# A change to a kernel

A Trainium2 kernel in Tile for eight cores. Each change is traced through the code before it is run; then its result is given, and at the end why.

## The inputs

From the reference program:

~~~python
D_MODEL = 1024
BATCH = 1
SEQ = 1024
DEPTH = 1
GRID_W = 64
CTX_LEN = 256
CHUNK = 64
EPS = 1e-6
NEG_BIG = -1e30
ML_HEADS = 4
ML_QK = D_MODEL // 8
ML_V = D_MODEL // 4
GLA_HEADS = 4
GLA_QK = D_MODEL // 8
GLA_V = D_MODEL // 4
GLA_RANK = 16
GLA_TAU = 16.0
CONV_K = 3
N_GROUPS = 4
EXPERTS_PER_GROUP = 4
N_EXPERTS = N_GROUPS * EXPERTS_PER_GROUP
TOP_K = 2
D_EXPERT = D_MODEL // 2
MOE_BLOCK = 128
ML_QK_W = ML_HEADS * ML_QK
ML_V_W = ML_HEADS * ML_V
GLA_QK_W = GLA_HEADS * GLA_QK
GLA_V_W = GLA_HEADS * GLA_V
IN_SIZES = (ML_QK_W, ML_QK_W, ML_V_W, ML_V_W, 4 * ML_HEADS,
            GLA_QK_W, GLA_QK_W, GLA_V_W, GLA_V_W, 2 * GLA_RANK,
            D_MODEL, D_MODEL)
IN_WIDTH = sum(IN_SIZES)
kernel_name = 'hybrid_mlstm_gla_hmoe_dit'
_drawn_inputs = setup_float32
def setup_float32(seed: int = 0) -> dict:
    key = jax.random.key(0)
    ks = jax.random.split(key, 26)
    def nrm(k, shape, scale):
        return jax.random.normal(k, shape, jnp.float32) * scale
    L = DEPTH
    d = D_MODEL
    inv = d ** -0.5
    gate_offset = jnp.array([0.0, 3.0], jnp.float32)[None, None, :, None]
    return {
        'x': nrm(ks[0], (BATCH, SEQ, d), 1.0),
        'c': nrm(ks[1], (BATCH, d), 1.0),
        'ctx': nrm(ks[2], (BATCH, CTX_LEN, d), 1.0),
        'c_ctx': nrm(ks[3], (d,), 1.0),
        'w_mod': nrm(ks[4], (L, d, 6 * d), 0.5 * inv),
        'b_mod': nrm(ks[5], (L, 6 * d), 0.01),
        'g_norm1': 1.0 + nrm(ks[6], (L, d), 0.1),
        'w_in': nrm(ks[7], (L, d, IN_WIDTH), inv),
        'ml_conv': nrm(ks[8], (L, CONV_K, CONV_K, 2 * ML_QK_W), 1.0 / CONV_K),
        'ml_conv_b': nrm(ks[9], (L, 2 * ML_QK_W), 0.01),
        'b_mgate': (nrm(ks[10], (L, 2, 2, ML_HEADS), 0.1) + gate_offset).reshape(L, 4 * ML_HEADS),
        'ml_norm': 1.0 + nrm(ks[11], (L, ML_V_W), 0.1),
        'gla_w2': nrm(ks[12], (L, 2, GLA_RANK, GLA_QK_W), GLA_RANK ** -0.5),
        'gla_b2': nrm(ks[13], (L, 2, GLA_QK_W), 0.01),
        'gla_norm': 1.0 + nrm(ks[14], (L, GLA_V_W), 0.1),
        'w_proj_m': nrm(ks[15], (L, ML_V_W, d), ML_V_W ** -0.5),
        'w_proj_g': nrm(ks[16], (L, GLA_V_W, d), GLA_V_W ** -0.5),
        'w_out': nrm(ks[17], (L, d, d), inv),
        'g_norm2': 1.0 + nrm(ks[18], (L, d), 0.1),
        'w_grp': nrm(ks[19], (L, d, N_GROUPS), inv),
        'b_grp': nrm(ks[20], (L, N_GROUPS), 0.01),
        'w_rexp': nrm(ks[21], (L, d, N_EXPERTS), inv),
        'b_rexp': nrm(ks[22], (L, N_EXPERTS), 0.01),
        'w_up': nrm(ks[23], (L, N_EXPERTS, d, 2 * D_EXPERT), inv),
        'w_down': nrm(ks[24], (L, N_EXPERTS, D_EXPERT, d), D_EXPERT ** -0.5),
        'g_final': 1.0 + nrm(ks[25], (d,), 0.1),
    }
def setup_float32(seed=0):
    import zlib
    import numpy as np
    out = dict(_drawn_inputs(seed))
    spreads = {}
    factors = {'ctx': 4.483,
     'c_ctx': 6.714,
     'b_mod': 4.567,
     'ml_conv_b': 23.532,
     'ml_norm': 4.913,
     'gla_w2': 2.827,
     'gla_b2': 27.295,
     'gla_norm': 4.153,
     'b_grp': 36.402,
     'b_rexp': 33.886}
    for name, (base, spread) in spreads.items():
        noise = np.random.default_rng([zlib.crc32(name.encode()), seed]).standard_normal(out[name].shape)
        drawn = base * np.exp(spread * noise) if base else spread * noise
        out[name] = __import__('jax').numpy.asarray(drawn.astype(out[name].dtype))
    for name, factor in factors.items():
        out[name] = (out[name] * factor).astype(out[name].dtype)
    return out
def setup_inputs():
    return {k: jnp.asarray(v).astype(jnp.bfloat16) for k, v in setup_float32(0).items()}
~~~

## The kernel

This version passes the check below. Parts that the changes do not touch are left out, as marked.

~~~python
import math
import concourse.bass as bass
from concourse import mybir
from concourse.kernels.custom_comms.mesh import tile_mesh_allgather_device, tile_mesh_alltoall_device, tile_mesh_reducescatter_device
F32 = mybir.dt.float32
BF = mybir.dt.bfloat16
ACT = mybir.ActivationFunctionType
ALU = mybir.AluOpType
AX = mybir.AxisListType
ds = bass.ds
GROUPS = [list(range(8))]
EPS = 1e-6
QSCALE = 128.0 ** -0.5
# ... lines 14 to 16 left out
def kernel(tc, ins, outs):
    nc = tc.nc
    V, S, G, T, Y = nc.vector, nc.scalar, nc.gpsimd, nc.tensor, nc.sync
# ... lines 20 to 28 left out
    def bc(ap, n):
        return ap.unsqueeze(ap.ndim if hasattr(ap, "ndim") else len(ap.shape)).to_broadcast(list(ap.shape) + [n])
    from contextlib import ExitStack
    with ExitStack() as es:
        cst = es.enter_context(tc.sbuf_pool(name="cst", bufs=1))
        big = es.enter_context(tc.sbuf_pool(name="big", bufs=1))
        es1 = ExitStack()
        hw = es.enter_context(tc.sbuf_pool(name="hw", bufs=1))
        psA = es.enter_context(tc.psum_pool(name="psA", bufs=4))
        psB = es.enter_context(tc.psum_pool(name="psB", bufs=2))
        psC = es.enter_context(tc.psum_pool(name="psC", bufs=2))
        def pa(shape, dt=F32):
            return psA.tile(shape, dt, name="pa")
        def pb(shape, dt=F32):
            return psB.tile(shape, dt, name="pb")
        def pc(shape, dt=F32):
            return psC.tile(shape, dt, name="pc")
        early = es1.enter_context(tc.sbuf_pool(name="early", bufs=1))
# ... lines 47 to 55 left out
        S.dma_start(out=xc[:], in_=ins["ctx"][0][ds(pid * 32, 32), :])
# ... lines 57 to 59 left out
        S.dma_start(out=rows[16:24, :], in_=ins["g_norm1"][0, :].rearrange("(k p) -> k p", p=128))
        cb = ins["ml_conv_b"][0, :].rearrange("(j n) -> j n", j=2)
        cw = ins["ml_conv"][0].rearrange("a b n -> (a b) n")
        G.dma_start(out=rows[30:32, :], in_=cb[:, ds(hd * 128, 128)])
        G.dma_start(out=rows[32:41, :], in_=cw[:, ds(hd * 128, 128)])
        G.dma_start(out=rows[41:50, :], in_=cw[:, ds(hd * 128 + 512, 128)])
        G.dma_start(out=rows[50:52, :], in_=ins["gla_b2"][0][:, ds(hd * 128, 128)])
# ... lines 67 to 96 left out
        def late_loads():
            S.copy(out=wout[0:1, 0, 0:1], in_=vsb[0:1, 4, 0:1])
            Y.dma_start(out=wout[:], in_=ins["w_out"][0].rearrange("(k p) n -> p k n", p=128))
            Y.dma_start(out=wr[:, :, 0:4], in_=ins["w_grp"][0].rearrange("(k p) n -> p k n", p=128))
            Y.dma_start(out=wr[:, :, 4:20], in_=ins["w_rexp"][0].rearrange("(k p) n -> p k n", p=128))
            Y.dma_start(out=br[:, 0:4], in_=ins["b_grp"][0:1, :].to_broadcast([128, 4]))
            Y.dma_start(out=br[:, 4:20], in_=ins["b_rexp"][0:1, :].to_broadcast([128, 16]))
            Y.dma_start(out=g2b[:], in_=ins["g_norm2"][0:1, :].to_broadcast([128, 1024]))
            Y.dma_start(out=gfb[:], in_=ins["g_final"][:].unsqueeze(0).to_broadcast([128, 1024]))
            Y.dma_start(out=ydram[:, :].rearrange("(p c) (a d) -> p (c a) d", p=128, d=256), in_=zrow[:].unsqueeze(1).to_broadcast([128, 32, 256]))
            for g_ in range(4):
                Y.dma_start(out=wdn[:, g_, :, :], in_=dn_src[g_, ds(jx, 1), ds(hf, 1), :, :, :].squeeze(1).squeeze(0))
# ... lines 109 to 111 left out
        G.affine_select(out=idf[:], in_=onesf[:], pattern=[[1, 128]], compare_op=ALU.is_equal, fill=0.0, base=0, channel_multiplier=-1)
        idb = cst.tile([128, 128], BF, name="idb")
        V.tensor_copy(out=idb[:], in_=idf[:])
# ... lines 115 to 119 left out
        G.affine_select(out=utri[:], in_=oneb[:], pattern=[[1, 128]], compare_op=ALU.is_gt, fill=0.0, base=0, channel_multiplier=-1)
# ... lines 121 to 132 left out
        pcols = pb([128, 64], BF)
        T.transpose(pcols[:, 0:52], rows[:, :], idb[0:52, 0:52])
        cols = cst.tile([128, 64], F32, name="cols")
        V.tensor_copy(out=cols[:, 0:52], in_=pcols[:, 0:52])
        cth = cst.tile([128, 16], F32, name="cth")
        S.activation(out=cth[:], in_=cols[:, 0:16], func=ACT.Tanh, scale=0.5)
        V.scalar_tensor_tensor(out=cth[:], in0=cth[:], scalar=1.0, in1=cols[:, 0:16], op0=ALU.add, op1=ALU.mult)
        cs = cst.tile([128, 2, 8], BF, name="cs")
        V.tensor_scalar(out=cs[:].rearrange("p a b -> p (a b)"), in0=cth[:], scalar1=0.5, scalar2=None, op0=ALU.mult)
# ... lines 142 to 146 left out
        V.scalar_tensor_tensor(out=xn[:], in0=xo[:], scalar=1.0, in1=xo[:], op0=ALU.mult, op1=ALU.mult, accum_out=ss[:, 0:1])
        V.scalar_tensor_tensor(out=cn[:], in0=xc[:], scalar=1.0, in1=xc[:], op0=ALU.mult, op1=ALU.mult, accum_out=ss[0:32, 1:2])
# ... lines 149 to 152 left out
        pt = pa([128, 8, 128], BF)
        for k in range(8):
            T.transpose(pt[:, k, :], xn[:, k * 128:(k + 1) * 128], idb[:])
        V.tensor_copy(out=hsend[:, :, 0:128], in_=pt[:])
        pt = pa([128, 8, 32], BF)
        for k in range(8):
            T.transpose(pt[:, k, :], cn[:, k * 128:(k + 1) * 128], idb[0:32, 0:32])
        V.tensor_copy(out=hsend[:, :, 128:160], in_=pt[:])
        hT0 = early.tile([128, 8, 8, 160], BF, name="hT0")
        tile_mesh_allgather_device(tc, hT0[:].rearrange("p r k t -> p r (k t)"), hsend[:].rearrange("p k t -> p (k t)"), "R p f -> S p R f", replica_groups=GROUPS, stream="h")
        def mod_part(wm, nv):
            pm = pb([128, 2, 2])
# ... lines 165 to 171 left out
        V.tensor_tensor(out=mine1[:], in0=pm[:], in1=bc(cols[:, 24:26], 2), op=ALU.add)
# ... lines 173 to 175 left out
        for v in range(2):
            V.tensor_copy(out=sh1[:, v, :].rearrange("p (r b) -> p r b", b=2), in_=ev1[:, 0:4, :].rearrange("p r (b v) -> p r b v", v=2)[:, :, :, v])
            V.scalar_tensor_tensor(out=A1[:, v, :].rearrange("p (r b) -> p r b", b=2), in0=ev1[:, 4:8, :].rearrange("p r (b v) -> p r b v", v=2)[:, :, :, v],
                                   scalar=1.0, in1=cols[:, 16:24].rearrange("p (r b) -> p r b", b=2), op0=ALU.add, op1=ALU.mult)
        hT = hw.tile([128, 8, 1280], BF, name="hT")
        for k in range(8):
            ox, ix = hT[:, k, 256:1280].rearrange("p (r t) -> p r t", t=128), hT0[:, :, k, 0:128]
            oc, ic = hT[:, k, 0:256].rearrange("p (r t) -> p r t", t=32), hT0[:, :, k, 128:160]
            V.tensor_scalar(out=ox, in0=ix, scalar1=A1[:, 0, k:k + 1], scalar2=sh1[:, 0, k:k + 1], op0=ALU.mult, op1=ALU.add)
            S.activation(out=oc, in_=ic, func=ACT.Identity, scale=A1[:, 1, k:k + 1], bias=sh1[:, 1, k:k + 1])
        dbg("hT", hT[:])
        V.tensor_copy(out=W[0:1, 0, 256:257], in_=hT0[0:1, 0, 0, 0:1])
        load_W2()
        mine2 = cst.tile([128, 2, 2], F32, name="mine2")
        ev2 = cst.tile([128, 8, 4], F32, name="ev2")
        SEG = [(0, 256), (256, 512), (768, 512)]
        vsb = big.tile([128, 10, 260], BF, name="vsb")
        G.memset(vsb[:, :, 256:260], 1.0)
        gate = big.tile([128, 8, 256], BF, name="gate")
        pay = big.tile([128, 8, 512], BF, name="pay")
        rcv = big.tile([128, 8, 512], BF, name="rcv")
        hss = cst.tile([128, 2, 8], F32, name="hss")
        wmod2 = pay[:].rearrange("p c n -> p (c n)").rearrange("p (a k n) -> p a k n", a=2, k=8)
        for p in range(2):
            Y.dma_start(out=wmod2[:, p, :, :], in_=wm_src[:, :, ds(pid * 256 + (p + 1) * 2048, 256)])
        def mod2():
            for p in range(2):
                pm = mod_part(wmod2[:, p, :, :], 1)
                V.tensor_tensor(out=mine2[:, p, :], in0=pm[:, :, 0], in1=cols[:, 26 + 2 * p:28 + 2 * p], op=ALU.add)
        es1.close()
        def proj_T(lhs, si):
            s0, sn = SEG[si]
            pt = pa([128, 512])
            for k in range(8):
                l = lhs(k)
                T.matmul(pt[0:l.shape[-1], 0:sn], lhsT=l, rhs=hT[:, k, s0:s0 + sn], start=(k == 0), stop=(k == 7))
            return pt
        def proj_vo(c):
            pt = pa([128, 512])
            n = 256 if c < 2 else 512
            for k in range(8):
                T.matmul(pt[:, 0:n], lhsT=hT[:, k, c * 128:(c + 1) * 128], rhs=W[:, k, 256:256 + n], start=(k == 0), stop=(k == 7))
            S.copy(out=vsb[:, c, 0:256], in_=pt[:, 0:256])
            return pt
        def proj_mg(c):
            pt = pa([128, 512])
            for k in range(8):
                T.matmul(pt[:, 0:256], lhsT=hT[:, k, (c + 2) * 128:(c + 3) * 128], rhs=W[:, k, 800:1056], start=(k == 0), stop=(k == 7))
            S.activation(out=pay[:, c, 256:512], in_=pt[:, 0:256], func=ACT.Tanh, scale=0.5)
        wpm = hT[:].rearrange("p k t -> p (k t)")[:, 0:8192].rearrange("p (k n) -> p k n", n=1024)
        wpg = W[:].rearrange("p k t -> p (k t)")[:, 0:8192].rearrange("p (k n) -> p k n", n=1024)
# ... lines 227 to 235 stand in the diff
            y = aw.tile([128, 256], BF, name="yrow")
            V.scalar_tensor_tensor(out=y[:], in0=h, scalar=hss[:, 1, c:c + 1], in1=gate[:, c, :], op0=ALU.mult, op1=ALU.mult)
            return y
        def fin_send(c, y):
            pt = pb([128, 2, 128], BF)
            for b in range(2):
                T.transpose(pt[:, b, :], y[:, b * 128:(b + 1) * 128], idb[:])
# ... lines 243 to 257 stand in the diff
            with ar as ar, aw as aw:
                nrm = ar.tile([128, 256], BF, name="nrm")
                Y.dma_start(out=nrm[:], in_=ins["ml_norm"][0:1, ds(hd * 256, 256)].to_broadcast([128, 256]))
                for r, off in enumerate([0, 8, 4, 12]):
                    V.tensor_copy(out=wx[:, :, 32 * r:32 * r + 1], in_=W[:, :, ds(hd + 768 + off, 1)])
                nrh = ar.tile([128, 256], BF, name="nrh")
                V.tensor_scalar(out=nrh[:], in0=nrm[:], scalar1=0.5, scalar2=None, op0=ALU.mult)
                qkx = [qkp[:, j, 0:1188].rearrange("p (r c) -> p r c", c=66) for j in range(2)]
                qkc = qkp[:, 1, 1188:1446]
                dgs = ar.tile([128, 18, 128], BF, name="dgs")
                for i in range(18):
                    V.tensor_scalar(out=dgs[:, i, :], in0=idb[:], scalar1=cols[:, 32 + i:33 + i], scalar2=None, op0=ALU.mult)
                gi = ar.tile([33, 1280], F32, name="gi")
                lf = ar.tile([33, 1280], F32, name="lf")
                af = ar.tile([33, 1280], F32, name="af")
                Fc = ar.tile([33, 1280], F32, name="Fc")
                M = ar.tile([33, 1280], F32, name="M")
                R = ar.tile([97, 1280], F32, name="R")
                for t_ in (gi, lf, af, R):
                    G.memset(t_[:], 0.0)
                def scan_pos(s0, sn):
                    return (256 - s0 - sn) if s0 < 256 else (256 + 1280 - s0 - sn)
                def bview(row, s0, sn):
                    p0 = scan_pos(s0, sn)
                    return row[32:33, p0:p0 + sn][:, ::-1]
                for si, (s0, sn) in enumerate(SEG):
                    pt = proj_T(lambda k: wx[:, k, :], si)
                    V.tensor_scalar(out=gi[0:1, s0:s0 + sn], in0=pt[0:1, 0:sn], scalar1=bg[0:1, :], scalar2=None, op0=ALU.add)
                    V.tensor_scalar(out=bview(gi, s0, sn), in0=pt[32:33, 0:sn], scalar1=bg[32:33, :], scalar2=None, op0=ALU.add)
                    S.activation(out=af[0:1, s0:s0 + sn], in_=pt[64:65, 0:sn], func=ACT.Abs, bias=bg[64:65, :])
                    S.activation(out=bview(af, s0, sn), in_=pt[96:97, 0:sn], func=ACT.Abs, bias=bg[96:97, :])
                    V.tensor_scalar(out=lf[0:1, s0:s0 + sn], in0=pt[64:65, 0:sn], scalar1=bg[64:65, :], scalar2=0.0, op0=ALU.add, op1=ALU.min)
                    V.tensor_scalar(out=bview(lf, s0, sn), in0=pt[96:97, 0:sn], scalar1=bg[96:97, :], scalar2=0.0, op0=ALU.add, op1=ALU.min)
                S.activation(out=af[:], in_=af[:], func=ACT.Exp, scale=-1.0)
                S.activation(out=af[:], in_=af[:], func=ACT.Ln, bias=1.0)
                V.tensor_tensor_scan(Fc[:], lf[:], af[:], 0.0, ALU.add, ALU.subtract)
                g = gi
                V.tensor_tensor(out=g[:], in0=gi[:], in1=Fc[:], op=ALU.subtract)
                V.tensor_tensor_scan(M[:], g[:], g[:], NEG, ALU.max, ALU.max)
                wu = lf
                V.tensor_tensor(out=wu[:].rearrange("p (c t) -> p c t", t=128), in0=g[:].rearrange("p (c t) -> p c t", t=128),
                                in1=M[:].rearrange("p (c t) -> p c t", t=128)[:, :, 127:128].to_broadcast([33, 10, 128]), op=ALU.subtract)
                enm = af
                V.tensor_tensor(out=enm[:], in0=Fc[:], in1=M[:], op=ALU.add)
                V.tensor_scalar(out=enm[:], in0=enm[:], scalar1=-88.0, scalar2=None, op0=ALU.max)
                G.tensor_copy(out=R[0:1, :], in_=g[0:1, :])
                for s0, sn in ((0, 256), (256, 1024)):
                    V.tensor_copy(out=R[32:33, s0:s0 + sn], in_=bview(g, s0, sn))
                S.activation(out=R[64:65, :], in_=wu[0:1, :], func=ACT.Exp)
                for s0, sn in ((0, 256), (256, 1024)):
                    S.activation(out=R[96:97, s0:s0 + sn], in_=bview(wu, s0, sn), func=ACT.Exp)
                S.activation(out=Fc[0:1, :], in_=enm[0:1, :], func=ACT.Exp, scale=-1.0)
                for s0, sn in ((0, 256), (256, 1024)):
                    S.activation(out=Fc[32:33, s0:s0 + sn], in_=bview(enm, s0, sn), func=ACT.Exp, scale=-1.0)
# ... lines 312 to 318 left out
                qk = ar.tile([128, 2, 1280], BF, name="qk")
                for j in range(2):
                    for si, (s0, sn) in enumerate(SEG):
                        if si == 0 and j == 0:
                            continue
                        pt = pa([128, 512])
                        if si == 0:
                            for dx in range(3):
                                T.matmul(pt[:, 0:256], lhsT=dgs[:, j * 9 + 3 + dx, :], rhs=qkc[:, dx:dx + 256], start=(dx == 0), stop=(dx == 2))
                        else:
                            r0 = 8 * (si - 1)
                            for dy in range(3):
                                for dx in range(3):
                                    i = dy * 3 + dx
                                    T.matmul(pt[:].rearrange("p (r c) -> p r c", c=64), lhsT=dgs[:, j * 9 + i, :], rhs=qkx[j][:, r0 + dy:r0 + dy + 8, dx:dx + 64], start=(i == 0), stop=(i == 8))
                        S.activation(out=qk[:, j, s0:s0 + sn], in_=pt[:, 0:sn], func=ACT.Silu, bias=cols[:, 30 + j:31 + j])
                colt = {nm: ar.tile([128, 2, 10], F32, name="col" + nm) for nm in ("g", "wu", "enm")}
                for q in range(3):
                    cc_ = range(4 * q, min(4 * q + 4, 10))
                    pt = pa([128, 4, 97])
                    for i, c in enumerate(cc_):
                        T.transpose(pt[:, i, :], R[:, c * 128:(c + 1) * 128], idf[0:97, 0:97])
                    for nm, r0 in (("g", 0), ("wu", 64)):
                        for d in range(2):
                            V.tensor_copy(out=colt[nm][:, d, 4 * q:4 * q + len(cc_)], in_=pt[:, 0:len(cc_), r0 + 32 * d])
                pt = pa([128, 10, 33])
                for c in range(10):
                    T.transpose(pt[:, c, :], Fc[:, c * 128:(c + 1) * 128], idf[0:33, 0:33])
                for d in range(2):
                    V.tensor_copy(out=colt["enm"][:, d, :], in_=pt[:, :, 32 * d])
                lnq = ar.tile([128, 1], F32, name="lnq")
                G.memset(lnq[:], math.log(QSCALE))
                ends = ar.tile([128, 2, 10], F32, name="ends")
                prev = ar.tile([128, 2, 10], F32, name="prev")
                dec = ar.tile([128, 2, 10], F32, name="dec")
                D = ar.tile([128, 2, 8, 128], BF, name="D")
                wq = ar.tile([128, 2, 8, 128], BF, name="wq")
                for d in range(2):
                    r = 32 * d
                    e = 127 if d == 0 else 0
                    pts = []
                    for si, (s0, sn) in enumerate(SEG):
                        pt = pa([128, 512])
                        T.matmul(pt[:, 0:sn], lhsT=onesf[r:r + 1, :], rhs=(M[0:1, s0:s0 + sn] if d == 0 else bview(M, s0, sn)), start=True, stop=True)
                        pts.append(pt)
                        V.tensor_copy(out=ends[:, d, s0 // 128:(s0 + sn) // 128], in_=pt[:, 0:sn].rearrange("p (c t) -> p c t", t=128)[:, :, e])
                    if d == 0:
                        V.tensor_copy(out=prev[:, 0, 1:10], in_=ends[:, 0, 0:9])
                        V.tensor_copy(out=prev[:, 0, 0:1], in_=ends[:, 0, 0:1])
                    else:
                        V.tensor_copy(out=prev[:, 1, 0:9], in_=ends[:, 1, 1:10])
                        V.tensor_copy(out=prev[:, 1, 9:10], in_=ends[:, 1, 0:1])
                        V.tensor_copy(out=prev[:, 1, 1:2], in_=ends[:, 1, 1:2])
                    V.tensor_tensor(out=dec[:, d, :], in0=prev[:, d, :], in1=ends[:, d, :], op=ALU.subtract)
                    for hf in range(2):
                        ps3 = pts[1 + hf][:].rearrange("p (c t) -> p c t", t=128)
                        aD = aw.tile([128, 4, 128], F32, name="aD")
                        V.tensor_tensor(out=aD[:], in0=bc(colt["g"][:, d, 2 + 4 * hf:6 + 4 * hf], 128), in1=ps3, op=ALU.subtract)
                        sg_ = 1 if d == 0 else -1
                        G.affine_select(out=aD[:], in_=aD[:], pattern=[[0, 4], [sg_, 128]], compare_op=ALU.is_ge, fill=NEG, base=0, channel_multiplier=-sg_)
                        S.activation(out=D[:, d, 4 * hf:4 * hf + 4, :], in_=aD[:], func=ACT.Exp)
                        aW = aw.tile([128, 4, 128], F32, name="aW")
                        V.tensor_tensor(out=aW[:], in0=bc(prev[:, d, 2 + 4 * hf:6 + 4 * hf], 128), in1=ps3, op=ALU.subtract)
                        S.activation(out=wq[:, d, 4 * hf:4 * hf + 4, :], in_=aW[:], func=ACT.Exp, bias=lnq[:])
                S.activation(out=dec[:], in_=dec[:], func=ACT.Exp)
                dbg("ml_qk", qk[:])
                kw = ar.tile([128, 2, 10, 128], BF, name="kw")
                for (c0, cn) in ((0, 2), (2, 8)):
                    pt = pb([128, 8, 128], BF)
                    for c in range(cn):
                        T.transpose(pt[:, c, :], qk[:, 1, (c0 + c) * 128:(c0 + c + 1) * 128], idb[:])
                    for d in range(2):
                        V.tensor_tensor(out=kw[:, d, c0:c0 + cn, :], in0=pt[:, 0:cn, :], in1=bc(colt["wu"][:, d, c0:c0 + cn], 128), op=ALU.mult)
# ... lines 392 to 403 stand in the diff
                        V.scalar_tensor_tensor(out=gate[:, c - 2, :], in0=tg[:], scalar=1.0, in1=nrh[:], op0=ALU.add, op1=ALU.mult)
# ... lines 405 to 411 stand in the diff
                        T.matmul(pt[:], lhsT=kw[:, d, j, :], rhs=vsb[:, j, 0:257], start=True, stop=True)
                        if i == 0:
                            V.tensor_copy(out=Cs[:, d, :], in_=pt[:])
                        else:
# ... lines 416 to 450 stand in the diff
            ar = tc.sbuf_pool(name="garm", bufs=1)
            aw = tc.sbuf_pool(name="garmw", bufs=3)
            with ar as ar, aw as aw:
                nrm = ar.tile([128, 256], BF, name="gnrm")
                Y.dma_start(out=nrm[:], in_=ins["gla_norm"][0:1, ds(hd * 256, 256)].to_broadcast([128, 256]))
                w2p = ar.tile([32, 2, 128], BF, name="w2p")
                G.memset(w2p[:], 0.0)
                for d in range(2):
                    Y.dma_start(out=w2p[16 * d:16 * d + 16, d, :], in_=ins["gla_w2"][0, d][:, ds(hd * 128, 128)])
                lrT = ar.tile([32, 1280], BF, name="lrT")
                for si, (s0, sn) in enumerate(SEG):
                    pt = proj_T(lambda k: W[:, k, 768:800], si)
                    S.copy(out=lrT[:, s0:s0 + sn], in_=pt[0:32, 0:sn])
                nrh = ar.tile([128, 256], BF, name="nrh")
                V.tensor_scalar(out=nrh[:], in0=nrm[:], scalar1=0.5, scalar2=None, op0=ALU.mult)
                ob = ar.tile([128, 128], BF, name="ob")
                G.memset(ob[:], 1.0)
                bdm = ar.tile([128, 4, 32], BF, name="bdm")
                G.affine_select(out=bdm[:], in_=ob[:].rearrange("p (a b) -> p a b", b=32), pattern=[[-32, 4], [0, 32]], compare_op=ALU.is_ge, fill=0.0, base=0, channel_multiplier=1)
                G.affine_select(out=bdm[:], in_=bdm[:], pattern=[[32, 4], [0, 32]], compare_op=ALU.is_ge, fill=0.0, base=31, channel_multiplier=-1)
                msk = ar.tile([128, 2, 128], BF, name="msk")
                bflat = bdm[:].rearrange("p a b -> p (a b)")
                G.affine_select(out=msk[:, 0, :], in_=bflat, pattern=[[1, 128]], compare_op=ALU.is_ge, fill=0.0, base=0, channel_multiplier=-1)
                G.affine_select(out=msk[:, 1, :], in_=bflat, pattern=[[-1, 128]], compare_op=ALU.is_ge, fill=0.0, base=0, channel_multiplier=1)
                rmask = ar.tile([128, 2, 4, 128], BF, name="rmask")
                G.memset(rmask[:], 1.0)
                G.memset(rmask[:, 0, :, 0:1], 0.0)
                G.memset(rmask[:, 1, :, 127:128], 0.0)
                qt = ar.tile([128, 2, 8, 128], BF, name="qt")
                qh = ar.tile([128, 2, 8, 128], BF, name="qh")
                kh = ar.tile([128, 2, 8, 128], BF, name="kh")
                qo = ar.tile([128, 2, 8, 128], BF, name="qo")
                kk = ar.tile([128, 2, 3, 8, 128], BF, name="kk")
                G.memset(kk[:], 0.0)
                G.memset(qo[:], 0.0)
                kn = ar.tile([128, 2, 10, 128], BF, name="kn")
                dec = ar.tile([128, 2, 10], F32, name="gdec")
                b = ar.tile([128, 1280], F32, name="gb")
                qkf = qkp[:].rearrange("p a b -> p (a b)")
                qs = qkf[:, 0:1024].rearrange("p (c t) -> p c t", t=128)
                ks = qkf[:, 1024:2304].rearrange("p (c t) -> p c t", t=128)
                I16 = 1.0 / 16
                mns, abs_ = [], []
                for d in range(2):
                    mn = aw.tile([128, 1280], F32, name="mn", tag="f", bufs=4)
                    ab = aw.tile([128, 1280], F32, name="ab", tag="f", bufs=4)
                    mns.append(mn)
                    abs_.append(ab)
                    for (s0, sn) in SEG:
                        pt = pa([128, 512])
                        T.matmul(pt[:, 0:sn], lhsT=w2p[:, d, :], rhs=lrT[:, s0:s0 + sn], start=True, stop=True)
                        S.activation(out=ab[:, s0:s0 + sn], in_=pt[:, 0:sn], func=ACT.Abs, bias=cols[:, 50 + d:51 + d])
                        V.tensor_scalar(out=mn[:, s0:s0 + sn], in0=pt[:, 0:sn], scalar1=cols[:, 50 + d:51 + d], scalar2=0.0, op0=ALU.add, op1=ALU.min)
                    S.activation(out=ab[:], in_=ab[:], func=ACT.Exp, scale=-1.0)
                onec = ar.tile([128, 1], F32, name="onec")
                S.activation(out=onec[:], in_=abs_[1][:, 0:1], func=ACT.Copy, scale=0.0, bias=1.0)
                for d in range(2):
                    S.activation(out=abs_[d][:], in_=abs_[d][:], func=ACT.Ln, bias=onec[:])
                for si in (1, 2):
                    pt = proj_T(lambda k: W[:, k, 0:128], si)
                    S.activation(out=qs[:, 4 * si - 4:4 * si, :], in_=pt[:].rearrange("p (c t) -> p c t", t=128), func=ACT.Copy, scale=QSCALE)
# ... lines 512 to 514 left out
                for c in range(10):
                    pt = proj_vo(c)
                    if c == 4:
                        late_loads()
                    if c == 8:
                        mod2()
                    if c >= 2:
                        tg = aw.tile([128, 256], BF, name="gtg")
                        S.activation(out=tg[:], in_=pt[:, 256:512], func=ACT.Tanh, scale=0.5)
                        V.scalar_tensor_tensor(out=tg[:], in0=tg[:], scalar=1.0, in1=pt[:, 256:512], op0=ALU.add, op1=ALU.mult)
                        G.tensor_tensor(out=gate[:, c - 2, :], in0=tg[:], in1=nrh[:], op=ALU.mult)
                for d in range(2):
                    mn, ab = mns[d], abs_[d]
                    V.tensor_tensor(out=mn[:], in0=mn[:], in1=ab[:], op=ALU.subtract)
                    for (s0, sn) in SEG:
                        rm = rmask[:, d, 0:sn // 128, :].rearrange("p a b -> p (a b)")
                        if d == 0:
                            V.tensor_tensor_scan(b[:, s0:s0 + sn], rm, mn[:, s0:s0 + sn], 0.0, ALU.mult, ALU.add)
                        else:
                            V.tensor_tensor_scan(b[:, s0:s0 + sn][:, ::-1], rm[:, ::-1], mn[:, s0:s0 + sn][:, ::-1], 0.0, ALU.mult, ALU.add)
                    dbg("gla_b%d" % d, b[:])
                    b3 = b[:].rearrange("p (c t) -> p c t", t=128)
                    bx = b3[:, 2:10, :]
                    e = 127 if d == 0 else 0
                    S.activation(out=dec[:, d, :], in_=b3[:, :, e], func=ACT.Exp, scale=I16)
                    E = aw.tile([128, 8, 128], BF, name="E", tag="h", bufs=3)
                    S.activation(out=E[:], in_=bx, func=ACT.Exp, scale=I16)
                    V.tensor_tensor(out=qt[:, d, :, :], in0=qs, in1=E[:], op=ALU.mult)
                    t1 = aw.tile([128, 10, 128], F32, name="t1", tag="f", bufs=4)
                    V.tensor_tensor(out=t1[:], in0=b3[:, :, e:e + 1].to_broadcast([128, 10, 128]), in1=b3, op=ALU.subtract)
                    Ek = aw.tile([128, 10, 128], BF, name="Ek", tag="h", bufs=3)
                    S.activation(out=Ek[:], in_=t1[:], func=ACT.Exp, scale=I16)
                    V.tensor_tensor(out=Ek[:], in0=Ek[:], in1=ks, op=ALU.mult)
                    for (c0, cn) in ((0, 2), (2, 8)):
                        pt = pb([128, 8, 128], BF)
                        for c in range(cn):
                            T.transpose(pt[:, c, :], Ek[:, c0 + c, :], idb[:])
                        S.copy(out=kn[:, d, c0:c0 + cn, :], in_=pt[:, 0:cn, :])
                    mid = 15 if d == 0 else 16
                    bs = b[:, 256:1280].rearrange("p (u t) -> p u t", t=32)
                    t2 = aw.tile([128, 8, 128], F32, name="t2", tag="f", bufs=4)
                    t2f = t2[:].rearrange("p a b -> p (a b)")
                    V.tensor_tensor(out=t2f.rearrange("p (u t) -> p u t", t=32), in0=bs, in1=bs[:, :, mid:mid + 1].to_broadcast([128, 32, 32]), op=ALU.subtract)
                    V.tensor_scalar(out=t2f, in0=t2f, scalar1=640.0, scalar2=-640.0, op0=ALU.min, op1=ALU.max)
                    E1 = aw.tile([128, 8, 128], BF, name="E1", tag="h", bufs=3)
                    S.activation(out=E1[:], in_=t2[:], func=ACT.Exp, scale=I16)
                    V.tensor_tensor(out=qh[:, d, :, :], in0=qs, in1=E1[:], op=ALU.mult)
                    E2 = aw.tile([128, 8, 128], BF, name="E2", tag="h", bufs=3)
                    S.activation(out=E2[:], in_=t2[:], func=ACT.Exp, scale=-I16)
                    V.tensor_tensor(out=kh[:, d, :, :], in0=ks[:, 2:10, :], in1=E2[:], op=ALU.mult)
                    for n in range(3):
                        if d == 0:
                            ts, rc, k0, k1 = n + 1, 32 * (n + 1) - 1, 0, 32 * (n + 1)
                        else:
# ... lines 569 to 581 stand in the diff
                Cb = ar.tile([128, 2, 8, 256], BF, name="gCb")
                orders = [list(range(10)), [1, 0] + list(range(9, 1, -1))]
                Cs = ar.tile([128, 2, 256], F32, name="gCs")
                for i in range(9):
                    for d in range(2):
                        j, nx = orders[d][i], orders[d][i + 1]
                        pt = pc([128, 257])
                        T.matmul(pt[:, 0:256], lhsT=kn[:, d, j, :], rhs=vsb[:, j, 0:256], start=True, stop=True)
                        if i == 0:
                            V.tensor_copy(out=Cs[:, d, :], in_=pt[:, 0:256])
                        else:
                            V.scalar_tensor_tensor(out=Cs[:, d, :], in0=Cs[:, d, :], scalar=dec[:, d, j:j + 1], in1=pt[:, 0:256], op0=ALU.mult, op1=ALU.add)
                        if nx >= 2:
                            S.copy(out=Cb[:, d, nx - 2, :], in_=Cs[:, d, :])
                    if i < 8:
                        proj_mg(i)
                load_proj()
                def scores(c):
                    sd = pa([128, 2, 128])
                    for d in range(2):
                        T.matmul(sd[:, d, :], lhsT=kh[:, d, c, :], rhs=qh[:, d, c, :], start=True, stop=True)
                    so = pb([128, 128])
                    for ts in range(4):
                        o = so[:, 32 * ts:32 * ts + 32]
                        mms = []
                        if ts >= 1:
                            mms.append((0, ts - 1))
                        if ts <= 2:
                            mms.append((1, ts))
                        for i, (d, n) in enumerate(mms):
                            T.matmul(o, lhsT=kk[:, d, n, c, :], rhs=qo[:, d, c, 32 * ts:32 * ts + 32], start=(i == 0), stop=(i == len(mms) - 1))
                    pm_ = aw.tile([128, 2, 128], F32, name="pm_")
                    V.tensor_tensor(out=pm_[:], in0=sd[:], in1=msk[:], op=ALU.mult)
                    V.tensor_tensor(out=pm_[:, 0, :], in0=pm_[:, 0, :], in1=so[:], op=ALU.add)
                    P = aw.tile([128, 128], BF, name="gP")
                    G.tensor_tensor(out=P[:], in0=pm_[:, 0, :], in1=pm_[:, 1, :], op=ALU.add)
                    return P
                Ps = {0: scores(0)}
                def stage_h(c):
                    if c < 7:
                        Ps[c + 1] = scores(c + 1)
                    nm = pa([128, 256])
                    T.matmul(nm[:], lhsT=Ps[c][:], rhs=vsb[:, 2 + c, 0:256], start=True, stop=False)
                    T.matmul(nm[:], lhsT=qt[:, 0, c, :], rhs=Cb[:, 0, c, :], start=False, stop=False)
                    T.matmul(nm[:], lhsT=qt[:, 1, c, :], rhs=Cb[:, 1, c, :], start=False, stop=True)
                    return nm[:]
                out_loop(stage_h, aw)
        ccm = tc.collective(replica_groups=GROUPS, shared_outs=[rcv[:], ev2[:]], sems=2)
        cca = ccm.__enter__()
        with tc.If(pid < 4) as cmp:
            mlstm()
        with cmp.Else():
            gla()
        post = es.enter_context(tc.sbuf_pool(name="post", bufs=1))
        wk = es.enter_context(tc.sbuf_pool(name="wk2", bufs=2))
        dbg("pay", pay[:])
        inc = cca.remote_dma_broadcast_einops(rcv[:], pay[:], remote_sem=cca.sems[0], rearrange="R P S F -> S P R F")
# ... lines 639 to 643 left out
        V.tensor_copy(out=wup[0:1, :, 0, :].rearrange("p g (s c) -> p g s c", s=2)[:, :, :, 0], in_=rcv[0:1, 0, 0:8].rearrange("p (g s) -> p g s", s=2))
# ... lines 645 to 647 left out
        def transpose_rows(src, dst, nblk):
            for b0 in range(0, nblk, 8):
                pt = pb([128, 8, 128], BF)
# ... lines 651 to 655 left out
        for n in range(2):
            o = slice(n * 512, (n + 1) * 512)
            p1 = pa([128, 512])
            for k in range(8):
                T.matmul(p1[:], lhsT=rcv[:, k // 2, (k % 2) * 128:(k % 2 + 1) * 128], rhs=wpm[:, k, o], start=(k == 0), stop=(k == 7))
            p2 = pa([128, 512])
# ... lines 662 to 669 left out
        V.tensor_copy(out=ev2b[:], in_=ev2[:])
        gt1h = gate[:].rearrange("p a b -> p (a b)")[:, 0:1024]
        sh2b = vsb[:].rearrange("p a b -> p (a b)")[:, 0:1024]
        A2b = vsb[:].rearrange("p a b -> p (a b)")[:, 1024:2048]
        gt2b = gate[:].rearrange("p a b -> p (a b)")[:, 1024:2048]
        for which, (p, r0, dst) in enumerate([(0, 0, gt1h), (0, 4, sh2b), (1, 0, A2b), (1, 4, gt2b)]):
            for half in range(2):
                pt = pa([128, 512])
                for kk in range(4):
                    k = half * 4 + kk
                    col = ev2b[:, r0 + k // 2, p * 2 + k % 2:p * 2 + k % 2 + 1]
                    T.matmul(pt[:, kk * 128:(kk + 1) * 128], lhsT=col.to_broadcast([128, 128]), rhs=idb[:], start=True, stop=True)
                o = dst[:, half * 512:(half + 1) * 512]
                if which == 0:
                    S.activation(out=o, in_=pt[:], func=ACT.Copy, scale=0.5)
# ... lines 685 to 699 left out
        for n in range(2):
            o = slice(n * 512, (n + 1) * 512)
            p1 = pa([128, 512])
# ... lines 703 to 709 left out
        V.tensor_tensor(out=st2[:, 2:3], in0=st2[:, 0:1], in1=st2[:, 1:2], op=ALU.add)
        V.tensor_scalar(out=st2[:, 2:3], in0=st2[:, 2:3], scalar1=1.0 / 1024, scalar2=EPS, op0=ALU.mult, op1=ALU.add)
        G.tensor_tensor(out=st2[:, 3:4], in0=st2[:, 2:3], in1=mhalf[:, 0:1], op=ALU.pow)
        h2 = post.tile([128, 1024], BF, name="h2", tag="h2")
        for n in range(2):
            o = slice(n * 512, (n + 1) * 512)
# ... lines 716 to 723 left out
        plg = pb([128, 20])
# ... lines 725 to 727 left out
        V.tensor_tensor(out=lg[:], in0=plg[:], in1=br[:], op=ALU.add)
# ... lines 729 to 734 left out
        V.tensor_reduce(out=gm, in_=lg[:, 0:4], axis=AX.X, op=ALU.max)
        V.tensor_scalar(out=eg, in0=lg[:, 0:4], scalar1=gm, scalar2=None, op0=ALU.subtract)
        ohg = rt[:, 8:12]
        V.tensor_scalar(out=ohg, in0=eg, scalar1=0.0, scalar2=None, op0=ALU.is_ge)
        S.activation(out=eg, in_=eg, func=ACT.Exp, accum_out=gs)
        V.tensor_tensor(out=ohg, in0=ohg, in1=desc4[:, 0:4], op=ALU.mult)
        V.tensor_reduce(out=rt[:, 2:3], in_=ohg, axis=AX.X, op=ALU.max)
        V.tensor_scalar(out=ohg, in0=ohg, scalar1=rt[:, 2:3], scalar2=None, op0=ALU.is_equal)
        off = rt[:, 12:16]
        V.tensor_scalar(out=off, in0=ohg, scalar1=1e30, scalar2=-1e30, op0=ALU.mult, op1=ALU.add)
        le = rt[:, 16:32]
        V.tensor_tensor(out=le.rearrange("p (g e) -> p g e", e=4), in0=lg[:, 4:20].rearrange("p (g e) -> p g e", e=4), in1=bc(off, 4), op=ALU.add)
# ... lines 747 to 754 left out
        V.scalar_tensor_tensor(out=le2, in0=oh1, scalar=-2e30, in1=le, op0=ALU.mult, op1=ALU.add)
        first_max(le2, m2, oh2, rt[:, 35:36])
        V.tensor_tensor(out=rt[:, 36:37], in0=m2, in1=m1, op=ALU.subtract)
        S.activation(out=rt[:, 37:38], in_=rt[:, 36:37], func=ACT.Exp)
        V.scalar_tensor_tensor(out=rt[:, 38:39], in0=rt[:, 37:38], scalar=1.0, in1=gs, op0=ALU.add, op1=ALU.mult)
        V.reciprocal(out=rt[:, 39:40], in_=rt[:, 38:39])
        V.tensor_tensor(out=rt[:, 40:41], in0=rt[:, 39:40], in1=rt[:, 37:38], op=ALU.mult)
        wts = rt[:, 96:112]
        V.tensor_scalar(out=wts, in0=oh1, scalar1=rt[:, 39:40], scalar2=None, op0=ALU.mult)
        V.scalar_tensor_tensor(out=wts16[:], in0=oh2, scalar=rt[:, 40:41], in1=wts, op0=ALU.mult, op1=ALU.add)
# ... lines 765 to 771 left out
        V.tensor_copy(out=wj[:], in_=wall[:].rearrange("p r (g j) -> p r g j", j=4)[:, :, :, ds(jx, 1)].squeeze(3))
        mk = post.tile([128, 8, 4], F32, name="mk")
        V.tensor_scalar(out=mk[:], in0=wj[:], scalar1=0.0, scalar2=None, op0=ALU.is_gt)
        mkb = post.tile([128, 8, 4], BF, name="mkb")
        V.tensor_copy(out=mkb[:], in_=mk[:])
        mkf = mkb[:].rearrange("p c g -> p (c g)")
        prk = pb([128, 2, 32])
# ... lines 779 to 781 left out
        V.tensor_copy(out=tot[:], in_=prk[:, 1, :].rearrange("p (c g) -> p g c", g=4))
# ... lines 783 to 785 left out
        V.tensor_tensor(out=nbt[:], in0=inc[:, :, 7:8].to_broadcast([128, 4, 8]), in1=thr[:].unsqueeze(1).to_broadcast([128, 4, 8]), op=ALU.is_gt)
        nb = post.tile([128, 3, 4], F32, name="nb")
        V.tensor_reduce(out=nb[:, 0, :], in_=nbt[:], axis=AX.X, op=ALU.add)
        V.tensor_tensor_scan(nb[:, 1, :], onesf[:, 0:4], nb[:, 0, :], 0.0, ALU.mult, ALU.add)
        V.tensor_tensor(out=nb[:, 2, :], in0=nb[:, 1, :], in1=nb[:, 0, :], op=ALU.subtract)
        gbf = post.tile([1, NB, 4], F32, name="gbf")
        V.tensor_tensor(out=gbf[:], in0=nb[0:1, 1, :].unsqueeze(1).to_broadcast([1, NB, 4]), in1=bc(iob[0:1, 0:NB], 4), op=ALU.is_le)
        gbr = post.tile([1, 16], F32, name="gbr")
        V.tensor_reduce(out=gbr[:, 0:NB], in_=gbf[:], axis=AX.X, op=ALU.add)
        V.tensor_scalar(out=gbr[:, 0:NB], in0=gbr[:, 0:NB], scalar1=3.0, scalar2=None, op0=ALU.min)
        V.tensor_copy(out=gbr[:, NB:NB + 1], in_=nb[0:1, 1, 3:4])
        gbi = post.tile([1, 16], I32, name="gbi")
        V.tensor_copy(out=gbi[:, 0:NB + 1], in_=gbr[:, 0:NB + 1])
        ex = post.tile([128, 4, 8], F32, name="ex")
        V.tensor_tensor(out=ex[:], in0=inc[:], in1=tot[:], op=ALU.subtract)
        V.scalar_tensor_tensor(out=ex[:], in0=bc(nb[:, 2, :], 8), scalar=128.0, in1=ex[:], op0=ALU.mult, op1=ALU.add)
        V.tensor_tensor(out=ex[:], in0=ex[:], in1=prk[:, 0, :].rearrange("p (c g) -> p g c", g=4), op=ALU.add)
        V.tensor_tensor(out=ex[:], in0=ex[:], in1=mk[:].rearrange("p c g -> p g c"), op=ALU.mult)
        pos = post.tile([128, 4, 8], F32, name="pos")
        V.tensor_reduce(out=pos[:, 0, :], in_=ex[:].rearrange("p g c -> p c g"), axis=AX.X, op=ALU.add)
        V.tensor_reduce(out=pos[:, 1, :], in_=mk[:], axis=AX.X, op=ALU.add)
        V.tensor_reduce(out=pos[:, 2, :], in_=wj[:], axis=AX.X, op=ALU.add)
        posi = post.tile([128, 3, 8], I32, name="posi")
        V.tensor_copy(out=posi[:, 0, :], in_=pos[:, 0, :])
        V.tensor_single_scalar(out=posi[:, 1, :], in_=posi[:, 0, :], scalar=7, op=ALU.arith_shift_right)
        V.tensor_single_scalar(out=posi[:, 2, :], in_=posi[:, 0, :], scalar=127, op=ALU.bitwise_and)
        bsl = post.tile([128, 2, 8], F32, name="bsl")
        V.tensor_copy(out=bsl[:], in_=posi[:, 1:3, :])
# ... lines 814 to 817 left out
        V.tensor_tensor(out=ohb[:, :, 3, :], in0=iob[:, 0:NB].unsqueeze(1).to_broadcast([128, 8, NB]), in1=bc(bsl[:, 0, :], NB), op=ALU.is_equal)
# ... lines 819 to 822 left out
        plist = pb([128, 4, NB])
# ... lines 824 to 842 left out
        def blk_in(xg):
            xgT = wk.tile([128, 8, 128], BF, name="xgT")
            pt = pb([128, 8, 128], BF)
# ... lines 846 to 850 left out
        def blk_up(b_, xgT, gv):
            pu = pa([128, 512])
# ... lines 853 to 859 left out
        def blk_act(ac):
            pt2 = pb([128, 2, 128], BF)
# ... lines 862 to 866 left out
        def blk_down(b_, acT, gv):
            yb = wk.tile([128, 1024], BF, name="yb")
            for n in range(2):
                py = pc([128, 512])
# ... lines 871 to 901 left out
        for n in range(2):
            o = slice(n * 512, (n + 1) * 512)
            py = pa([128, 512])
# ... lines 905 to 919 left out
~~~

## The check

Each version is built for the chip and then run in the instruction-level simulator with its race detector on. The run must end, and the outputs must be finite and agree with the reference within bounds. A version can fail by a data race, a semaphore race, a deadlock, NaN or inf, wrong values, a read of memory that it has not written, or a refusal by the build. The simulator fills memory that was never written with NaN and refuses most reads of bytes that still belong to an earlier tile. Tile gives a tile its slot at its first write; tiles of one tag take their slots in the order in which the code first writes them, while other ready work may be reordered; a deadlock over slots is found when the kernel is built. The race detector takes semaphore waits and drains, with what follows from them, as order. Queue order serves between TensorE's matmuls and transposes, except in the row-tile case below; on another engine it does not order a compute instruction's write after an earlier compute instruction's read, whatever the distance. It also counts as data races, when nothing orders them, two engines on one PSUM bank and 32-partition quadrant, reads included; two matmuls from different row tiles of one tiling mode into one bank and quadrant; and two Pool instructions in which different Q7 cores both read or both write the same 16 partitions, the cores being counted from each operand's start partition. A wait on an engine's compute instruction covers its earlier compute instructions. Most reads of SBUF or PSUM bytes last written under another tensor's name are refused, padding included.

## Change 1, to the kernel above

~~~diff
--- before.py
+++ after.py
@@ -227,9 +227,10 @@
         def load_proj():
             Y.dma_start(out=wpm, in_=ins["w_proj_m"][0].rearrange("(k p) n -> p k n", p=128))
             Y.dma_start(out=wpg, in_=ins["w_proj_g"][0].rearrange("(k p) n -> p k n", p=128))
-        def fin_norm(c, h, aw):
+        def fin_sq(c, h, aw):
             jk = aw.tile([128, 256], BF, name="jk2", bufs=1)
             S.activation(out=jk[:], in_=h, func=ACT.Square, accum_out=hss[:, 0, c:c + 1])
+        def fin_rs(c):
             V.tensor_scalar(out=hss[:, 1, c:c + 1], in0=hss[:, 0, c:c + 1], scalar1=1.0 / 256, scalar2=EPS, op0=ALU.mult, op1=ALU.add)
             G.tensor_tensor(out=hss[:, 1, c:c + 1], in0=hss[:, 1, c:c + 1], in1=mhalf[:, 0:1], op=ALU.pow)
         def fin_gate(c, h, aw):
@@ -243,15 +244,17 @@
             S.copy(out=pay[:, c, 0:256].rearrange("p (b t) -> p b t", t=128), in_=pt[:])
         def out_loop(stage_h, aw):
             hs, ys = {}, {}
-            for t in range(8 + 2):
+            for t in range(8 + 3):
                 if t < 8:
                     hs[t] = stage_h(t)
+                if 2 <= t < 10:
+                    ys[t - 2] = fin_gate(t - 2, hs[t - 2], aw)
+                if t < 8:
+                    fin_sq(t, hs[t], aw)
                 if 1 <= t < 9:
-                    ys[t - 1] = fin_gate(t - 1, hs[t - 1], aw)
-                if t < 8:
-                    fin_norm(t, hs[t], aw)
-                if t >= 2:
-                    fin_send(t - 2, ys[t - 2])
+                    fin_rs(t - 1)
+                if t >= 3:
+                    fin_send(t - 3, ys[t - 3])
         def mlstm():
             ar = tc.sbuf_pool(name="arm", bufs=1)
             aw = tc.sbuf_pool(name="armw", bufs=3)
@@ -392,12 +395,17 @@
                 qw = wq
                 for d in range(2):
                     V.tensor_tensor(out=qw[:, d, :, :], in0=qk[:, 0, 256:1280].rearrange("p (c t) -> p c t", t=128), in1=wq[:, d, :, :], op=ALU.mult)
-                for c in range(10):
+                P = dgs[:].rearrange("p a b -> p (a b)")[:, 0:2048].rearrange("p (d c t) -> p d c t", d=2, c=8)
+                for h_ in range(2):
+                    sp = pb([128, 4, 128])
+                    for i in range(4):
+                        c = 4 * h_ + i
+                        cs_ = slice((2 + c) * 128, (3 + c) * 128)
+                        T.matmul(sp[:, i, :], lhsT=qk[:, 1, cs_], rhs=qk[:, 0, cs_], start=True, stop=True)
+                    for d in range(2):
+                        V.scalar_tensor_tensor(out=P[:, d, 4 * h_:4 * h_ + 4, :], in0=sp[:], scalar=QSCALE, in1=D[:, d, 4 * h_:4 * h_ + 4, :], op0=ALU.mult, op1=ALU.mult)
+                def vo(c):
                     pt = proj_vo(c)
-                    if c == 4:
-                        late_loads()
-                    if c == 8:
-                        mod2()
                     if c >= 2:
                         tg = aw.tile([128, 256], BF, name="tg")
                         S.activation(out=tg[:], in_=pt[:, 256:512], func=ACT.Tanh, scale=0.5)
@@ -405,7 +413,19 @@
                 Cb = ar.tile([128, 2, 8, 257], BF, name="Cb")
                 orders = [list(range(10)), [1, 0] + list(range(9, 1, -1))]
                 Cs = ar.tile([128, 2, 257], F32, name="Cs")
+                vorder = [0, 1, 2, 9, 3, 8, 4, 7, 5, 6]
+                vo(0)
+                vo(1)
                 for i in range(9):
+                    if 2 <= 2 * i + 2 < 10:
+                        vo(vorder[2 * i + 2])
+                        vo(vorder[2 * i + 3])
+                    if i == 2:
+                        late_loads()
+                    if i == 3:
+                        mod2()
+                    if i >= 4:
+                        proj_mg(i - 4)
                     for d in range(2):
                         j, nx = orders[d][i], orders[d][i + 1]
                         pt = pc([128, 257])
@@ -416,35 +436,27 @@
                             V.scalar_tensor_tensor(out=Cs[:, d, :], in0=Cs[:, d, :], scalar=dec[:, d, j:j + 1], in1=pt[:], op0=ALU.mult, op1=ALU.add)
                         if nx >= 2:
                             S.copy(out=Cb[:, d, nx - 2, :], in_=Cs[:, d, :])
-                    if i < 8:
-                        proj_mg(i)
-                load_proj()
-                P = dgs[:].rearrange("p a b -> p (a b)")[:, 0:2048].rearrange("p (d c t) -> p d c t", d=2, c=8)
-                for h_ in range(2):
-                    sp = pb([128, 4, 128])
-                    for i in range(4):
-                        c = 4 * h_ + i
-                        cs_ = slice((2 + c) * 128, (3 + c) * 128)
-                        T.matmul(sp[:, i, :], lhsT=qk[:, 1, cs_], rhs=qk[:, 0, cs_], start=True, stop=True)
+                den = pc([128, 2, 8])
+                for c in range(8):
                     for d in range(2):
-                        V.scalar_tensor_tensor(out=P[:, d, 4 * h_:4 * h_ + 4, :], in0=sp[:], scalar=QSCALE, in1=D[:, d, 4 * h_:4 * h_ + 4, :], op0=ALU.mult, op1=ALU.mult)
+                        T.matmul(den[:, d, c:c + 1], lhsT=P[:, d, c, :], rhs=vsb[:, 2 + c, 256:257], start=True, stop=False)
+                        T.matmul(den[:, d, c:c + 1], lhsT=qw[:, d, c, :], rhs=Cb[:, d, c, 256:257], start=False, stop=True)
+                rd = ar.tile([128, 2, 8], F32, name="rd")
+                V.scalar_tensor_tensor(out=rd[:], in0=den[:], scalar=-1.0, in1=colt["enm"][:, :, 2:10], op0=ALU.mult, op1=ALU.max)
+                V.tensor_tensor(out=rd[:], in0=rd[:], in1=den[:], op=ALU.max)
+                V.reciprocal(out=rd[:], in_=rd[:])
                 def stage_h(c):
-                    hs = aw.tile([128, 256], F32, name="hs")
-                    rds, nms = [], []
+                    hs = aw.tile([128, 256], F32, name="hs", bufs=4)
+                    nm = pa([128, 2, 256])
                     for d in range(2):
-                        nm = pa([128, 257])
-                        T.matmul(nm[:], lhsT=P[:, d, c, :], rhs=vsb[:, 2 + c, 0:257], start=True, stop=False)
-                        T.matmul(nm[:], lhsT=qw[:, d, c, :], rhs=Cb[:, d, c, :], start=False, stop=True)
-                        nms.append(nm)
-                        rds.append(aw.tile([128, 1], F32, name="rd%d" % d))
-                    for nm, rd, d in zip(nms, rds, range(2)):
-                        V.tensor_scalar(out=rd[:], in0=nm[:, 256:257], scalar1=-1.0, scalar2=colt["enm"][:, d, 2 + c:3 + c], op0=ALU.mult, op1=ALU.max)
-                    for nm, rd in zip(nms, rds):
-                        V.tensor_tensor(out=rd[:], in0=rd[:], in1=nm[:, 256:257], op=ALU.max)
-                    for nm, rd in zip(nms, rds):
-                        V.reciprocal(out=rd[:], in_=rd[:])
-                    S.activation(out=hs[:], in_=nms[0][:, 0:256], func=ACT.Copy, scale=rds[0][:])
-                    V.scalar_tensor_tensor(out=hs[:], in0=nms[1][:, 0:256], scalar=rds[1][:], in1=hs[:], op0=ALU.mult, op1=ALU.add)
+                        T.matmul(nm[:, d, :], lhsT=P[:, d, c, :], rhs=vsb[:, 2 + c, 0:256], start=True, stop=False)
+                        T.matmul(nm[:, d, :], lhsT=qw[:, d, c, :], rhs=Cb[:, d, c, 0:256], start=False, stop=True)
+                    if c < 3:
+                        proj_mg(5 + c)
+                    if c == 3:
+                        load_proj()
+                    S.activation(out=hs[:], in_=nm[:, 0, :], func=ACT.Copy, scale=rd[:, 0, c:c + 1])
+                    V.scalar_tensor_tensor(out=hs[:], in0=nm[:, 1, :], scalar=rd[:, 1, c:c + 1], in1=hs[:], op0=ALU.mult, op1=ALU.add)
                     return hs[:]
                 out_loop(stage_h, aw)
         def gla():
@@ -569,13 +581,13 @@
                             ts, rc, k0, k1 = n, 32 * (n + 1), 32 * (n + 1), 128
                         ref = bx[:, :, rc:rc + 1]
                         tq = aw.tile([128, 8, 32], F32, name="tq", tag="f", bufs=4)
-                        V.tensor_tensor(out=tq[:], in0=bx[:, :, 32 * ts:32 * ts + 32], in1=ref.to_broadcast([128, 8, 32]), op=ALU.subtract)
+                        G.tensor_tensor(out=tq[:], in0=bx[:, :, 32 * ts:32 * ts + 32], in1=ref.to_broadcast([128, 8, 32]), op=ALU.subtract)
                         Eq = aw.tile([128, 8, 32], BF, name="Eq", tag="h", bufs=3)
                         S.activation(out=Eq[:], in_=tq[:], func=ACT.Exp, scale=I16)
                         V.tensor_tensor(out=qo[:, d, :, 32 * ts:32 * ts + 32], in0=qs[:, :, 32 * ts:32 * ts + 32], in1=Eq[:], op=ALU.mult)
                         w = k1 - k0
                         tk = aw.tile([128, 8, 96], F32, name="tk", tag="f", bufs=4)
-                        V.tensor_tensor(out=tk[:, :, 0:w], in0=ref.to_broadcast([128, 8, w]), in1=bx[:, :, k0:k1], op=ALU.subtract)
+                        G.tensor_tensor(out=tk[:, :, 0:w], in0=ref.to_broadcast([128, 8, w]), in1=bx[:, :, k0:k1], op=ALU.subtract)
                         Ekk = aw.tile([128, 8, 96], BF, name="Ekk", tag="h", bufs=3)
                         S.activation(out=Ekk[:, :, 0:w], in_=tk[:, :, 0:w], func=ACT.Exp, scale=I16)
                         V.tensor_tensor(out=kk[:, d, n, :, k0:k1], in0=ks[:, 2:10, k0:k1], in1=Ekk[:, :, 0:w], op=ALU.mult)
~~~

### Trace

1. The diff in order.
   - `fin_norm` is split into `fin_sq` (ScalarE, `jk2`, `hss[:, 0, c]`) and `fin_rs` (VectorE then Pool, `hss[:, 1, c]`).
   - `out_loop` runs 11 trips, with the gate two trips behind `stage_h` and the send three.
   - mlstm: `P` (a view of `dgs`) and its `sp` (tag pb) move ahead of the value projections, which become `vo(c)`.
   - The state loop interleaves `vo`, `late_loads`, `mod2` and `proj_mg`.
   - New `den` (tag pc, [128,2,8]) and `rd` (SBUF); `hs` gets bufs=4; `nm` becomes one pa tile [128,2,256]; `proj_mg(5..7)` and `load_proj` move into `stage_h`.
   - gla: the `tq` and `tk` subtractions move from VectorE to Pool (tag f).

2. `out_loop` indices. t=0: `stage_h(0)`, `fin_sq(0)`. t=1: `stage_h(1)`, `fin_sq(1)`, `fin_rs(0)`. t=2: `fin_gate(0)` reads `hss[:, 1, 0]`, written at t=1. t=3: `fin_gate(1)`, then `fin_send(0)` with `ys[0]` from t=2. t=8: `fin_gate(6)`, `fin_rs(7)`, `fin_send(5)`. t=9: `fin_gate(7)`, `fin_send(6)`. t=10: `fin_send(7)`. Each index runs 0 to 7 once, and each value is written before its reader.

3. Does the longer delay exhaust a ring? In gla `stage_h` returns `nm[:]`, a psA slot, now held from trip t to trip t+2. psA has 4. First writes run sd0, sd1, nm0, sd2, nm1, sd3, nm2, sd4, nm3. At nm2 the live tiles are at most nm0, nm1, sd3, nm2: four. sd4 can take sd3's slot once `pm_[:]`'s multiply has read it. nm3 then needs nm0's slot or sd4's; nm0 is released by `fin_gate(0)`, which depends only on nm0, `hss` and `gate`. None of those waits for nm3. At t=7 no new `sd` is written, so the pressure falls. If slots were taken in strict rotation, nm2 would follow nm0 in slot 2 and wait for `fin_gate(0)`, which is still free to run. No cycle exists. `so` and `fin_send`'s pb tiles each drain through one reader that needs no later pb tile.

4. SBUF rings. In mlstm `hs[t]` lives through trip t+2, so three are alive and bufs=4 suffices. `yrow` needs two of three. `jk2` keeps its single buffer, written only by ScalarE's Square. Growth in mlstm is one 1 KiB `hs` buffer and a 64-byte `rd`, with the small `rd0`/`rd1` tiles gone. The total cannot be formed, but the growth is small, and the printed gla tiles (about 90 KiB) exceed the printed mlstm tiles (about 84 KiB).

5. `P` ahead of everything: `dgs[:]...[:, 0:2048]` overwrites diagonals that the conv matmuls read. Those were all traced before the Silu writes of `qk`, and the `sp` matmuls read `qk`; the write after read of `dgs` between TensorE and VectorE is an overlap in one tile, which Tile orders. `D` is complete by then. `qw` is the in-place `wq`, still written earlier. Each `sp[:, i, :]` is a closed single-matmul group, so a later `start` that clears the bank's bits destroys no open sum.

6. Does every state matmul find its `vsb` row? `vo(0)` and `vo(1)` come first; i=0 adds 2 and 9, i=1 adds 3 and 8, i=2 adds 4 and 7, i=3 adds 5 and 6, and at i=4 the test `2 * i + 2 < 10` stops. Reads (d=0, d=1): i=0 uses 0,1; i=1 uses 1,0; i=2 uses 2,9; i=4 uses 4,7; i=8 uses 8,3. All are written. Column 256 is the memset of ones, untouched by `S.copy`. All `gate` rows exist before `out_loop`.

7. `late_loads` at i=2 reads `vsb[0:1, 4, 0:1]`, written by `vo(4)` in the same trip just before. Whether its destinations overlay other storage is in left-out lines; its placement after row 4 is retained.

8. Does `proj_mg` overwrite `wmod2` before `mod2` reads it? `wmod2` covers all 4096 elements of `pay`. `mod2` comes at i=3 and `proj_mg(0)` at i=4; i=8 runs `proj_mg(4)`. Trips 0, 1, 2 of `stage_h` run 5, 6, 7. `load_proj` at c=3 overwrites `hT` and `W`, after the last `proj_mg` read; these are views of the same tiles, so the DMA waits for TensorE. The first `fin_send` into `pay` is at t=3. All eight rows are covered.

9. `den` accumulation. Sixteen columns share one bank, and every pair begins with `start=True`. The Trainium skill's PSUM page says that this clears the bits of the whole bank in the quadrants written, not data. For d=0, c=0: overwrite, then add, closed. Next d=1, c=0 clears bits, overwrites column 8, adds. No group is open across another's `start`, and TensorE completes matmuls in order. Finished columns keep their data. `Cb[:, 0]` gets rows 0 to 7 for nx=2..9; `Cb[:, 1]` gets 7 at i=1 down to 0 at i=8, so all operands exist. `den` takes a pc slot as the last state tiles drain, and `rd` releases it.

10. `rd` arithmetic: max(-den, enm), then max with den, then reciprocal, the former formula on 16 columns. `colt["enm"][:, :, 2:10]` is [128,2,8], matching. Each VectorE instruction has at most one PSUM tensor input, as required. `rd[:, d, c:c + 1]` is a legal [128,1] scale.

11. `nm` [128,2,256] fp32 is exactly 2048 bytes, one bank. The d=0 group stops before d=1 starts, so its data survives the clear. Could ScalarE read `nm[:, 0, :]` while TensorE writes `nm[:, 1, :]`, a bank collision? The read is traced after all four matmuls, and Tile serializes two engines on one bank within a tensor. VectorE's read of `nm[:, 1, :]` follows ScalarE's through `hs`. Closed by that ordering.

12. Pool subtractions: `bx`, `ref`, `tq`, `tk` are SBUF fp32 starting at partition 0, so each Q7 core keeps its own 16 partitions; no PSUM is touched. `tk[:, :, 0:w]` is wholly written before Exp reads it. The d=1 scan rewrites `b` on VectorE after Pool's reads, a cross-engine hazard inside one tile that Tile waits on. Tag f: mn0, ab0, mn1, ab1 fill four slots; the d=0 subtraction and scans free two, enough for t1, t2, tq, tk in turn, each released by ScalarE or VectorE without needing a later f tile. Tag h follows the same chain.

13. Weighing: no wrong index, open accumulation group or slot cycle turned up. The riskiest new access is gla's `nm` held in psA for three trips, closed by the count of four and by `fin_gate(0)` not needing nm3; next is the shared `nm` bank, closed by tracing order. The forecast is that the check is met.

Verdict before the run: it passes the check (chance of passing: 86 in 100).

### Result

The version passed the check.

## Why change 1 passed

A near version read memory that it had not written, or went out of bounds:

~~~text
concourse.bass_interp.WorkerFailure: Worker process crashed during simulation: 1 (exit code 1), 2 (exit code 1), 3 (exit code 1), 4 (exit code 1)
Worker 1 raised RuntimeError: Attempt to read data for sbuf tensor vsb_293 (id: 48) accessed memory that's uninitialized
(The other workers' errors are in this exception's `raised`, and on stderr.)
~~~

From that version to this one:

~~~diff
--- before.py
+++ after.py
@@ -421,5 +421,5 @@
                         vo(vorder[2 * i + 2])
                         vo(vorder[2 * i + 3])
-                    if i == 1:
+                    if i == 2:
                         late_loads()
                     if i == 3:
~~~

The place most easily broken is the first line of `late_loads`, `S.copy(out=wout[0:1, 0, 0:1], in_=vsb[0:1, 4, 0:1])`. It reads one element of row 4 of `vsb`, so that row must already be written by `S.copy(out=vsb[:, c, 0:256], in_=pt[:, 0:256])` in `proj_vo(4)`. The `G.memset(vsb[:, :, 256:260], 1.0)` does not cover column 0.

The kernel before the change ran `c` in ascending order and called `late_loads` under `if c == 4`, directly after `proj_vo(4)`. The change projects rows in the order `vorder = [0, 1, 2, 9, 3, 8, 4, 7, 5, 6]`. Trip `i == 0` adds rows 2 and 9, `i == 1` adds 3 and 8, and `i == 2` adds 4 and 7. With `if i == 2:` the call comes after `vo(4)` and `vo(7)`, so the element exists.

The near version differs only in `if i == 1:`. There rows 0, 1, 2, 9, 3 and 8 were written, row 4 was not. Its message names `vsb_293` as uninitialized. Four workers crashed, as many as the cores that take the `pid < 4` arm, though the message does not tie worker numbers to `pid`; `gla` keeps `if c == 4` with rows in order.

The deciding rule comes from the check: a copy such as this `S.copy` may not read memory never written. The code supplies the order.

The trace in hindsight. Step 7 decided it: it places `late_loads` after `vo(4)` in trip `i == 2`, and step 6 lists the rows that each trip adds, which shows why one trip earlier would have failed. The left-out lines that step 7 mentions, on what the `late_loads` destinations overlay, and step 4's SBUF total, which could not be formed, are settled by the pass for this version. So are the doubts over slot rings in steps 3 and 12 and over shared banks in steps 9 and 11, as far as the build and simulator go; a chip run was not run.

To carry over. When a change reorders the writes to rows of a tile, list the rows written before each fixed-index read of it, including a one-element copy that only gates later loads.
